# A change to a kernel

A Trainium2 kernel in raw Bass. Each change is traced through the code before it is run; then its result is given, and at the end why.

## The inputs

From the reference program:

~~~python
D_MODEL = 1024
BATCH = 1
SEQ = 1024
DEPTH = 1
CHUNK = 64
Q_BLOCK = 128
EPS = 1e-6
MIX_WIDTH = D_MODEL
SB_HEAD_DIM = 64
SB_HEADS = (MIX_WIDTH // 2) // SB_HEAD_DIM
SB_WIDTH = SB_HEADS * SB_HEAD_DIM
MLA_V = 64
MLA_HEADS = (MIX_WIDTH - SB_WIDTH) // MLA_V
MLA_WIDTH = MLA_HEADS * MLA_V
MLA_NOPE = 64
MLA_ROPE = 32
MLA_Q_RANK = 384
MLA_KV_RANK = 256
ROPE_THETA = 10000.0
IN_SPLITS = (SB_WIDTH, SB_WIDTH, SB_WIDTH, MLA_Q_RANK, MLA_KV_RANK, MLA_ROPE)
IN_WIDTH = sum(IN_SPLITS)
MEM_TOKENS = 256
MEM_HEADS = 4
MEM_HEAD_DIM = D_MODEL // MEM_HEADS
N_GROUPS = 4
EXPERTS_PER_GROUP = 4
N_EXPERTS = N_GROUPS * EXPERTS_PER_GROUP
EXPERT_TOP_K = 2
EXPERT_FF = 512
kernel_name = "hybrid_stickbreak_mla_mem_hmoe_layer"
~~~

The reference program's inputs, by name, type and shape:

~~~text
x: float32 [1, 1024, 1024]
mem: float32 [1, 256, 1024]
positions: int32 [1, 1024]
norm_mix_g: float32 [1024]
w_in: float32 [1024, 2208]
mla_q_norm_g: float32 [384]
w_uq: float32 [384, 768]
mla_kv_norm_g: float32 [256]
w_ukv: float32 [256, 1024]
mla_qn_g: float32 [64]
mla_qr_g: float32 [32]
mla_kn_g: float32 [64]
mla_kr_g: float32 [32]
sb_out_g: float32 [512]
mla_out_g: float32 [512]
w_o: float32 [1024, 1024]
norm_mem_g: float32 [1024]
mem_src_g: float32 [1024]
w_mq: float32 [1024, 1024]
w_mkv: float32 [1024, 2048]
mem_qhead_g: float32 [256]
mem_khead_g: float32 [256]
w_mo: float32 [1024, 1024]
norm_moe_g: float32 [1024]
w_group: float32 [1024, 4]
b_group: float32 [4]
w_router: float32 [1024, 16]
b_router: float32 [16]
w_gate: float32 [16, 1024, 512]
w_up: float32 [16, 1024, 512]
w_down: float32 [16, 512, 1024]
~~~

## The kernel

This version passes the check below. Parts that the changes do not touch are left out, as marked.

~~~python
import math
import numpy as np
import concourse.bass as bass
from concourse import mybir
from contextlib import ExitStack
F32 = mybir.dt.float32
F32R = mybir.dt.float32r
BF16 = mybir.dt.bfloat16
I32 = mybir.dt.int32
ACT = mybir.ActivationFunctionType
ALU = mybir.AluOpType
AX = mybir.AxisListType
P = 128
SEQ, DM, MEM = 1024, 1024, 256
T, DC, MT = SEQ // P, DM // P, MEM // P
EPS = 1e-6
HEADS, HD = 8, 64
PAIRS = HEADS // 2
NOPE, ROPE = 64, 32
QK = NOPE + ROPE
HALF = ROPE // 2
QR, KVR = 384, 256
SBW = HEADS * HD
MLA0 = 3 * SBW
MLAW = QR + KVR + ROPE
THETA = 10000.0
MH, MHD = 4, 256
NG, EG = 4, 4
NE, FF = NG * EG, 512
FC = FF // P
GRP = 4
UNITS = {"sb": [(p, g) for g in (1, 0) for p in range(PAIRS)], "mla": [(p, g) for g in (0, 1) for p in range(PAIRS)]}
N_UNITS = 2 * PAIRS
ROWS = 2 * GRP
SLOTS = (2 * SEQ) // P + NE
TAB = SLOTS + 2
PARTS = 4
BIG = 64.0
class Steps:
    def __init__(self, eng, own):
        self.eng, self.own, self.counts, self.last = eng, own, {}, None
    def __call__(self, ins, sem=None):
        sem = self.own if sem is None else sem
        self.counts[sem.name] = self.counts.get(sem.name, 0) + 1
        ins.then_inc(sem, 1)
        self.last = (sem, self.counts[sem.name])
    def settle(self):
        self.eng.wait_ge(*self.last)
def blocks(kind, u):
    return GRP * (UNITS[kind][u][1] + 1)
GROUPS = (("w_v", 2 * SBW, SBW), ("w_q", 0, SBW), ("w_k", SBW, SBW), ("w_cq", MLA0, QR), ("w_ckv", MLA0 + QR, KVR + ROPE),
          ("w_mk0", 0, 512), ("w_mk1", 512, 512), ("w_mv0", 1024, 512), ("w_mv1", 1536, 512))
IN_GROUPS = 5
MO = len(GROUPS)
N_PRODUCTS = (T,) * IN_GROUPS + (MT, MT, 4, 4, 2 * DC)
PRODUCTS = [(g, i) for g, n in enumerate(N_PRODUCTS) for i in range(n)]
# ... lines 57 to 72 stand in the diff
               ("mla", 4): {j: (2 * j + 4, 2 * j + 5) for j in range(-1, 2)},
               ("mla", "last short"): {j: (2 * j + 2, 2 * j + 3) for j in range(3)}}
def plan(table, kind, u):
    return table[kind, "last short" if kind == "mla" and u == PAIRS - 1 else blocks(kind, u)]
def late_heads(u, j):
# ... lines 78 to 85 stand in the diff
        for half in range(n):
            rounds.append(((kind, key, half), engine))
    for t in range(T):
        add("x", t, "dve")
    add("last_values", 0, "act", 1)
    for i in range(T):
        add("cq", i, "act", 1)
    for i in range(T - 3):
        add("ckv", i, "act", 1)
    for m in range(MT):
        add("mem", m, "dve")
    for i in range(T - 3, T):
        add("ckv", i, "act", 1)
    for m in range(MT):
        add("mk", m, "act")
    for u in range(N_UNITS):
        for j in range(blocks("sb", u)):
            for a in range(2):
                rounds.append((("sb", u, j, a), "act"))
    for i in range(T - 1):
        add("kf", i, "act")
        add("qf", i, "act")
    for u in range(N_UNITS):
        for j in range(blocks("mla", u)):
            for a in range(2):
                rounds.append((("mla", u, j, a), "act"))
            if late_heads(u, j):
                add(late_heads(u, j), T - 1, "act")
    for j in range(T):
        if j == T - 1:
            add("hT", 0, "dve")
        add("stats", j, "dve", 1)
    for j in range(T - 1):
        add("mqT", j, "act")
        add("hT", j + 1, "dve")
        if j >= 1:
            add("tT", j - 1, "act")
        add("pT", j, "dve")
        if j >= 1:
            add("router", j - 1, "act", 1)
            if j < T - 2:
                add("logits", j - 1, "dve", 1)
    add("mqT", T - 1, "act")
    add("logits", T - 3, "dve", 1)
    add("pT", T - 1, "dve")
    for j in (T - 2, T - 1):
        add("tT", j, "act")
        add("router", j, "dve", 1)
    add("rank", 0, "dve", 1)
    return rounds
def moe_layer(nc, x, mem, positions, norm_mix_g, w_in, mla_q_norm_g, w_uq, mla_kv_norm_g, w_ukv,
              mla_qn_g, mla_qr_g, mla_kn_g, mla_kr_g, sb_out_g, mla_out_g, w_o, norm_mem_g,
              mem_src_g, w_mq, w_mkv, mem_qhead_g, mem_khead_g, w_mo, norm_moe_g, w_group, b_group,
              w_router, b_router, w_gate, w_up, w_down, out, debug=None):
    ROUNDS = transposition_rounds()
    ROUND = {key: i for i, (key, _) in enumerate(ROUNDS)}
    LAST = {(kind, u): ROUND[kind, u, blocks(kind, u) - 1, 1] for kind in ("sb", "mla") for u in range(N_UNITS)}
# ... lines 143 to 148 left out
    mkT_dram = nc.dram_tensor("mkT_spill", [P, DC * MEM], F32).ap()
    mvo_dram = nc.dram_tensor("mv_times_w_mo_spill", [P, DC * DM], F32).ap()
    v_dram = nc.dram_tensor("value_rows_behind_a_zero_row", [SEQ + 1, SBW], F32).ap()
    tn_dram = nc.dram_tensor("tn_rows", [SEQ, DM], F32).ap()
    ctx = ExitStack()
    with ctx:
        def sem(name):
            return ctx.enter_context(nc.semaphore(name))
        def small(name, shape, dt=F32):
            return ctx.enter_context(nc.sbuf_tensor(name, shape, dt))
        ARENA = 50720
        arena = small("arena", [P, ARENA])
        base = nc.sbuf_base - 4 * ARENA
        def over(name, dt, at, *dims):
            assert at + math.prod(dims) <= ARENA
            return nc.alloc_sbuf_tensor_at(name, [P, *dims], dt, offset=base + 4 * at)
        psum = ctx.enter_context(nc.psum_tensor("psum", [P, 8, 512], F32))
        def cut(at, *dims):
            n = math.prod(dims)
            assert at + n <= ARENA
            v = arena[:, at:at + n]
            if len(dims) == 2:
                v = v.rearrange("p (a b) -> p a b", a=dims[0])
            elif len(dims) == 3:
                v = v.rearrange("p (a b c) -> p a b c", a=dims[0], b=dims[1])
            return v
        junk = cut(50176, 544)
        junk_b = junk.bitcast(BF16)
        mixT = cut(8192, DC, SEQ)
        hn = (over("hn_high", F32R, 0, DC, SEQ), over("hn_rest", F32R, 8192, DC, SEQ))
        XIN = 4
        xin = cut(32768, XIN, DM)
        mem_in = cut(21504, MT, DM)
        w_raw, w_split = [], []
        for g, (name, _, n) in enumerate(GROUPS):
            at = 24576 if g % 2 else 16384
            w_raw.append(cut(at, DC, n))
            w_split.append((over(name + "_high", F32R, at + DC * n, DC, n), over(name + "_rest", F32R, at, DC, n)))
        cn_q = cut(30720, 2, QR)
        cn_kv = cut(23552, 2, KVR)
        mn = (over("mn_high", F32R, 0, DC, MEM), over("mn_rest", F32R, 2048, DC, MEM))
        k_raw = cut(4096, MT, DM)
        mkT0 = cut(6144, DC, MEM)
        mvT = cut(14336, DC, MEM)
        mvo0 = cut(8192, DC, DM)
        wmo_sb = cut(25600, 3, 2, DM)
        qT = cut(32768, PAIRS, SEQ)
        kT = cut(36864, PAIRS, SEQ)
        v_sb = cut(40960, T, SBW)
        cT = cut(45056, 5, SEQ)
        v_ahead = cut(45056, T, SBW)
        v_last = cut(49152, SBW)[0:T, :]
# ... lines 201 to 219 stand in the diff
        v_mla = cut(32768, T, SBW)
        w_q = cut(12288, 3, HEADS * QK)
        w_kv = ((cut(14592, 512), cut(15104, 512)), (cut(15616, 512), junk[:, 0:512]))
        sq_q = cut(36864, 2, HEADS, QK)
# ... lines 224 to 230 stand in the diff
                for a in range(2):
                    if b == 0 and r in (0, 3):
                        p_short[r, a, b] = cut(39424 + (P * GRP if r == 0 else 0) * 2 + P * (r + 1) * a, P * (r + 1))
                    else:
                        p_short[r, a, b] = cut(at, P * (r + 1))
                        at += P * (r + 1)
        def p_row(u, r, a):
            return p_long(u, r, a) if u >= PAIRS else p_short[r, a, u % 2]
        pT_sb = cut(48128, 4, 512)
        wo_raw = over("w_o_raw", F32, 0, DC, DM)
        wo_split = (over("w_o_high", F32R, 16384, DC, DM), over("w_o_rest", F32R, 0, DC, DM))
        wmq_raw = over("w_mq_raw", F32, 24576, DC, DM)
        wmq_split = (over("w_mq_high", F32R, 32768, DC, DM), over("w_mq_rest", F32R, 24576, DC, DM))
        mvo_raw = over("mvo_raw", F32, 0, DC, DM)
        mvo_split = (over("mvo_high", F32R, 16384, DC, DM), over("mvo_rest", F32R, 0, DC, DM))
        mix_split = (over("mix_high", F32R, 40960, 2, DC, P), over("mix_rest", F32R, 43008, 2, DC, P))
        mix_first = (over("mix_high_of_tile_0", F32R, 36864, DC, P), over("mix_rest_of_tile_0", F32R, 37888, DC, P))
        x_in = cut(45056, 2, DM)
        mix_sqs = (cut(38912, DC, P), cut(47104, DC, P))
        h1T = (over("h1T_high", F32R, 40960, DC, P), over("h1T_rest", F32R, 41984, DC, P))
        h1T_first = (h1T[0], over("h1T_rest_of_tile_0", F32R, 43008, DC, P))
        mq_sb = cut(43008, DM)
        mqT = cut(44032, DC, P)
        mp = cut(45056, MH, MEM)
        mpT = (over("mem_probs_high", F32R, 45056, DC, P), over("mem_probs_rest", F32R, 46080, DC, P))
        tn = mq_sb
        tT = mqT
        moe_g = cut(47104, DM)
        mkT1 = cut(48128, DC, MEM)
        h2 = mixT
        stage = (over("gate_stage", F32, 24576, DC, FF), over("up_stage", F32, 36864, DC, FF),
                 over("down_stage", F32, 0, FC, DM))
        split = ((over("gate_high", F32R, 28672, DC, FF), over("gate_rest", F32R, 32768, DC, FF)),
                 (over("up_high", F32R, 16384, DC, FF), over("up_rest", F32R, 20480, DC, FF)),
                 (over("down_high", F32R, 4096, FC, DM), over("down_rest", F32R, 40960, FC, DM)))
        xg = cut(45056, DM)
        xT = (over("rows_high", F32R, 46080, DC, P), over("rows_rest", F32R, 47104, DC, P))
        hrow = cut(48128, FF)
        hTe = (over("hidden_high", F32R, 48992, FC, P), over("hidden_rest", F32R, 49504, FC, P))
        mp_last = cut(40960, MH, MEM)
        eq, og, sel, sel2, o1, o2, o12 = (cut(40960 + T * EG * i, T, EG) for i in range(7))
        by_group = cut(41184, T * EG, NG)
        place = cut(41312, T, NE)
        picked = cut(41440, 2 * T, NE)
        mark = cut(41696, 2 * T, NE)
        ones_r = over("ones_rounded", F32R, 41984, P)[:, :]
        before_r = over("before_rounded", F32R, 42112, P)[:, :]
        marks = over("marks_of_both", F32R, 42240, T + 1, NE)[:, :, :]
        above = cut(42384, NE, T - 1)
        onehot = over("onehot", F32R, 42496, 2 * T, P)
        token_at = over("token_at", F32R, 44544, 2 * T, TAB)
        share_at = over("share_at", F32R, 48992, 2 * T, 2, TAB)
        ysb = cut(8192, DM)
        ident = small("ident", [P, P])
        before = small("before", [P, P])
# ... lines 286 to 378 left out
        s_t = sem("transposition_bank_full")
# ... lines 380 to 503 left out
        def scores_of(kind, n):
            if kind == "mla" and n < ROWS * PAIRS:
# ... lines 506 to 508 left out
        def _(sp):
            def rows(t):
                return slice(t * P, (t + 1) * P)
            def load_tile(n):
                if n >= XIN:
                    sp.wait_ge(s_t, ROUND[("x", n - XIN, 1)] + 1)
# ... lines 515 to 528 left out
            first = chunks(w_in, GROUPS[0][1], GROUPS[0][1] + SBW)
            for i in range(4):
                sp.dma_start(w_raw[0][:, 2 * i:2 * i + 2, :], first[:, 2 * i:2 * i + 2, :]).then_inc(s_w0[i], 16)
# ... lines 532 to 574 left out
            sp.wait_ge(s_te["act"], EMPTIED[ROUND[("mk", 1, 1)]][1])
# ... lines 576 to 589 left out
            for h in range(HEADS):
                sp.wait_ge(s_ms, ROWS * (PAIRS + h // 2 + 1))
# ... lines 592 to 630 left out
            last = sp.snap(n_slots - 1)
            with sp.Fori(0, last) as s:
# ... lines 633 to 642 left out
        def _(pool):
# ... lines 644 to 669 left out
            for n in range(ROWS * N_UNITS):
                u, r, a = row("sb", n)
                t = GRP * UNITS["sb"][u][1] + r
# ... lines 673 to 761 left out
        def _(act):
# ... lines 763 to 766 left out
            def empty(key, dst, src):
                i = ROUND[key]
                act.wait_ge(s_t, i + 1)
# ... lines 770 to 783 left out
            def input_high(key, dst):
                for half in range(2):
                    i = ROUND[(*key, half)]
                    act.wait_ge(s_t, i + 1)
# ... lines 788 to 814 left out
            def down_turned(kind, i):
                j = ROUND[(kind, i, 0)]
                act.wait_ge(s_t, j + 1)
                first, n = (0, 3) if kind == "cq" else (3, 2)
                for c in range(n):
                    do(act.activation(cT[:, first + c, i * P:(i + 1) * P], bank(j % 2)[:, c * P:(c + 1) * P], ACT.Copy,
                                      scale=gcq[:, first + c:first + c + 1]), s_te["act"] if c == n - 1 else None)
# ... lines 822 to 864 left out
            empty(("last_values", 0, 0), v_lastT.rearrange("p a b -> p (a b)"), bank(ROUND["last_values", 0, 0] % 2)[:, 0:PAIRS * T])
# ... lines 866 to 904 left out
                do(act.activation(dst[:, :, :].rearrange("p a b -> p (a b)"), src, ACT.Sin), s_rot)
            weight_high(8)
            def mem_key_turned(m):
                for half in range(2):
                    j = ROUND[("mk", m, half)]
                    act.wait_ge(s_t, j + 1)
                    src = bank(j % 2).rearrange("p (h c m) -> p h c m", h=2, c=2)
                    for c in range(2):
                        do(act.activation(mkT0[:, 4 * half + c:4 * half + 4:2, m * P:(m + 1) * P], src[:, :, c, :], ACT.Copy,
                                          scale=gmh[:, c:c + 1]), s_te["act"] if c else None)
            for m in range(MT):
                mem_key_turned(m)
            act.wait_ge(s_const, 1)
            do(act.activation(m2, tiny, ACT.Sigmoid))
            def take(n):
                u, r, a = row("sb", n)
                L = P * (GRP * UNITS["sb"][u][1] + r + 1)
                src = pair(1 + a)[:, 0:L]
                act.wait_ge(s_s, n + 1)
                if n >= FAILS:
                    act.wait_ge(s_w, n - FAILS + 1)
                do(act.activation(f_sb[:, n % FAILS, 0:L], src, ACT.Sigmoid, scale=-(HD ** -0.5)), s_f)
            def spread(kind, bufs, u, j, a, s_done):
                i = ROUND[kind, u, j, a]
                k = round_number(kind, u, j, a)
                lo = P * max(0, j - GRP * UNITS[kind][u][1])
                if k >= 4:
                    act.wait_ge(s_done, k - 3)
                empty((kind, u, j, a), bufs[:, k % 4, lo:512], bank(i % 2)[:, lo:512])
            def mvo_taken(n):
                act.wait_ge(s_pr, FIRST_OF[MO] + n + 1)
                do(act.activation(mvo0[:, n // 2, 512 * (n % 2):512 * (n % 2) + 512], mvo_bank(n), ACT.Copy), s_pc["act"])
            def attention(kind, bufs, s_done, one):
                for n in range(ROWS):
                    one(n)
                    if kind == "sb" and n >= 1:
                        mvo_taken(2 * n - 2)
                        mvo_taken(2 * n - 1)
                    if kind == "mla" and n in (1, 3):
                        up_turned("kf" if n == 1 else "qf", T - 2)
                if kind == "sb":
                    for i in (2 * DC - 2, 2 * DC - 1):
                        mvo_taken(i)
                for u in range(N_UNITS):
                    more = u + 1 < N_UNITS
                    steps = plan(ROW_STEPS, kind, u)
                    if kind == "mla" and not more:
                        act.wait_ge(s_mo, PAIRS)
                        mix_high_and_square(0)
                    if kind == "sb" and u == 0:
                        act.wait_ge(s_spill, 16)
                    for j in range(-1, blocks(kind, u)):
# ... lines 957 to 966 stand in the diff
                            c = 2 * (u - PAIRS) + (j == 5)
                            do(act.activation(wo_split[0][:, c, :], wo_raw[:, c, :], ACT.Copy, scale=gmix[:, c:c + 1]), s_woh)
            attention("sb", wT_sb, s_pv, take)
            do(act.activation(singles[:, 1:2], tiny, ACT.Exp))
            act.wait_ge(s_cr, 2)
            def up_turned(kind, i):
                for half in range(2):
                    j = ROUND[(kind, i, half)]
                    act.wait_ge(s_t, j + 1)
                    do(act.activation((mkT_h if kind == "kf" else mqT_h)[0:QK, 4 * half:4 * half + 4, i * P:(i + 1) * P],
                                      bank(j % 2)[0:QK, :].rearrange("p (a b) -> p a b", a=4), ACT.Copy,
                                      scale=gk96[0:QK, 0:1] if kind == "kf" else 1.0), s_te["act"])
            for i in range(T):
                if i < T:
                    rq, rkv = crst[:, i:i + 1], crst[:, T + i:T + i + 1]
                    qf, kf = qfs[i % 3], kfs[i % 3]
                    act.wait_ge(s_p3, 2 * i + 1)
                    if i >= 2:
                        act.wait_ge(s_red, i - 1)
                    if i >= 3:
                        act.wait_ge(s_t, ROUND[("kf", i - 3, 1)] + 1)
                    for half in range(2):
                        hs = slice(4 * half, 4 * half + 4)
                        kv = bank(6 + half).rearrange("p (a b) -> p a b", a=4)
                        do(act.activation(sq_k[:, i % 2, hs, :], kv[:, :, 0:NOPE], ACT.Square, scale=rkv))
                        do(act.activation(kf[:, hs, 0:NOPE], kv[:, :, 0:NOPE], ACT.Copy, scale=rkv))
                        do(act.activation(v_mla[:, i, 4 * half * HD:(4 * half + 4) * HD].rearrange("p (a b) -> p a b", a=4),
                                          kv[:, :, NOPE:NOPE + HD], ACT.Copy, scale=rkv), s_q3 if half else None)
                if i >= 2:
                    up_turned("kf", i - 2)
                if i < T:
                    act.wait_ge(s_p3, 2 * i + 2)
                    if i >= 3:
                        act.wait_ge(s_t, ROUND[("qf", i - 3, 1)] + 1)
                    for half in range(2):
                        hs = slice(4 * half, 4 * half + 4)
                        src = bank(4 + half)[:, 0:4 * QK].rearrange("p (a b) -> p a b", a=4)
                        do(act.activation(sq_q[:, i % 2, hs, :], src, ACT.Square, scale=rq))
                        do(act.activation(qf[:, hs, :], src, ACT.Copy, scale=rq), s_q3 if half else None)
                if i >= 2:
                    up_turned("qf", i - 2)
            def exps(n):
# ... lines 1009 to 1017 stand in the diff
                                  bias=nb[:, n % 4:n % 4 + 1], accum_out=rs[:, n % 4:n % 4 + 1]), s_e)
            def tile_of(j):
                return slice(ORDER[j] * P, (ORDER[j] + 1) * P)
            def mix_high_and_square(j):
                do(act.activation(mix_of(0, j), mixT[:, :, tile_of(j)], ACT.Copy), s_mxh)
                if j >= 1:
                    act.wait_ge(s_msq, j)
                do(act.activation(mix_sqs[min(j, 1)], mixT[:, :, tile_of(j)], ACT.Square), s_mxq)
            attention("mla", pT_sb, s_mpv, exps)
            def wide(key2, dst, sem_=None):
                for half in range(2):
                    i = ROUND[(*key2, half)]
                    act.wait_ge(s_t, i + 1)
                    do(act.activation(dst[:, 4 * half:4 * half + 4, :].rearrange("p a b -> p (a b)"), bank(i % 2), ACT.Copy),
                       sem_ if sem_ is not None else s_te["act"])
            def mean_square_of(j, to, sem_):
                do(act.activation(junk_b[:, 0:DM].rearrange("p (a b) -> p a b", a=DC), mixT[:, :, tile_of(j)],
                                  ACT.Square, scale=DM ** -0.5, accum_out=to), sem_)
                do.settle()
            def high(s, part, used, steps=range(PARTS)):
                n = (DC if part < 2 else FC) // PARTS
                act.wait_ge(s_st[part], 16 * s + 16)
                if used is not None:
                    act.wait_ge(used, s)
                for c in steps:
                    k = slice(n * c, n * c + n)
                    act.activation(split[part][0][:, k, :], stage[part][:, k, :], ACT.Copy).then_inc(s_hi[part], 1)
            act.wait_ge(s_t, LAST["mla", N_UNITS - 1] + 1)
            act.wait_ge(s_pos, 32)
            for j in range(T):
                act.wait_ge(s_mo, PAIRS if j < T - GRP else N_UNITS)
                if j >= 2:
                    act.wait_ge(s_om, 2 * (j - 1))
                if j >= 1:
                    mix_high_and_square(j)
                if j == 0:
                    act.wait_ge(s_mpv, prod_count("mla", N_UNITS - 1))
                if j >= 2:
                    act.wait_ge(s_h1, 2 * (j - 1))
                    mean_square_of(j - 2, mst[:, j - 2:j - 1], s_h1q)
                act.wait_ge(s_wmq[j], 16)
                do(act.activation(wmq_split[0][:, j, :], wmq_raw[:, j, :], ACT.Copy, scale=ghq[:, j:j + 1]), s_wqh)
            wide(("hT", 0), h1T[0], s_hth1)
            for j in (T - 2, T - 1):
                act.wait_ge(s_h1, 2 * (j + 1))
                mean_square_of(j, mst[:, j:j + 1], s_h1q)
            def query_squares(j, half):
                act.wait_ge((s_mqf, s_mq)[half], j + 1)
                for h in (2 * half, 2 * half + 1):
                    do(act.activation(junk_b[:, 0:MHD], pair(1)[:, MHD * h:MHD * (h + 1)], ACT.Square,
                                      scale=MHD ** -0.5, accum_out=m4[:, h:h + 1]))
# ... lines 1069 to 1091 left out
            for j in range(T - 1):
                if j >= 2:
                    act.wait_ge(s_t, ROUND[("router", j - 2, 0)] + 1)
# ... lines 1095 to 1110 left out
                if j >= 1:
                    i = ROUND["router", j - 1, 0]
                    if j >= 2:
                        act.wait_ge(s_t, ROUND["logits", j - 2, 0] + 1)
                    empty(("router", j - 1, 0), strips, bank(i % 2)[:, 0:P])
            act.wait_ge(s_t, ROUND[("router", T - 3, 0)] + 1)
# ... lines 1117 to 1131 left out
            act.wait_ge(s_t, ROUND[("router", T - 2, 0)] + 1)
# ... lines 1133 to 1170 left out
        def _(dve):
# ... lines 1172 to 1207 left out
            def input_rest(key, split_):
                for half in range(2):
                    i = ROUND[(*key, half)]
# ... lines 1211 to 1279 left out
            for i in range(T):
                taken(2, i, kT[:, i % 4, 512 * (i // 4):512 * (i // 4) + 512])
                if i == 0:
                    dve.wait_ge(s_va, 32)
                do(dve.tensor_tensor(v_sb[:, i, :], v_ahead[:, i, :], v_sb[:, i, :], ALU.subtract), s_vd)
                if i == 1:
                    weight_rest(3)
            weight_rest(4)
            rstds(4)
            dve.wait_ge(s_gcol, 16)
            weight_rest(5)
            for m in range(MT):
                input_rest(("mem", m), mn)
            weight_rest(6)
            weight_rest(7)
            dve.wait_ge(s_gain, 16 * GAINS)
            do(dve.memset(gk96[NOPE:QK, 0:1], 1.0))
            do(dve.tensor_tensor(gk96[0:NOPE, 0:1], gk96[0:NOPE, 0:1], gk96[0:NOPE, 1:2], ALU.mult))
            one(dve.tensor_tensor(gmh[:, 0:2], gmh[:, 0:2], gmh[:, 2:4], ALU.mult))
            dve.wait_ge(*copied(FIRST_OF[IN_GROUPS + 2] - 1))
            one(dve.tensor_scalar(mst[:, :], mst[:, :], EPS, None, ALU.add))
            rsqrt(rst[:, :], mst[:, :])
            for j in range(MT):
                c = slice(3 * T + MH * j, 3 * T + MH * j + MH)
                kv = k_raw[:, j, :].rearrange("p (a b) -> p a b", a=MH)
                do(dve.tensor_tensor(kv, kv, rst[:, c].unsqueeze(2).to_broadcast([P, MH, MHD]), ALU.mult), s_mkn)
            one(dve.tensor_copy(crst[:, :], rst[:, 0:3 * T]), s_cr)
            weight_rest(8)
            def mem_values_taken(g):
                for i in range(4):
                    m = FIRST_OF[g] + i
                    dve.wait_ge(s_pr, m + 1)
                    do(dve.tensor_copy(mvT[:, 4 * (g - 7) + i, :], product_bank(m)[:, 0:MEM]), s_pc["dve"])
            mem_values_taken(7)
            dve.wait_ge(s_rot, 2)
            one(dve.tensor_tensor(kr_all, kr_all, crst[:, 2 * T:3 * T].unsqueeze(2).to_broadcast([P, T, ROPE]), ALU.mult))
            one(dve.tensor_tensor(kr_all, kr_all, gk96[:, NOPE:QK].unsqueeze(1).to_broadcast([P, T, ROPE]), ALU.mult))
            rotate(kr_all, cos[:, :, :], sin[:, :, :])
            one(dve.tensor_copy(posf[:, :], pos_i[:, :]), s_cr)
            mem_values_taken(8)
            def out_rows(kind, u, s_prod, s_copied, chunk0):
                p, g = UNITS[kind][u]
                dve.wait_ge(s_prod, prod_count(kind, u))
                dst, src = mixT[:, chunk0 + p, 512 * g:512 * (g + 1)], bank(6 + u % 2)
                if kind == "sb":
                    last = v_lastT[:, p, GRP * g:GRP * g + GRP].unsqueeze(2).to_broadcast([P, GRP, P])
                    do(dve.tensor_tensor(dst.rearrange("p (a b) -> p a b", a=GRP), src.rearrange("p (a b) -> p a b", a=GRP),
                                         last, ALU.add), s_copied)
                else:
                    do(dve.tensor_copy(dst, src), s_copied)
            dve.wait_ge(s_te["act"], EMPTIED[ROUND["last_values", 0, 0]][1])
            for n in range(ROWS * N_UNITS):
# ... lines 1332 to 1338 stand in the diff
                    dve.wait_ge(s_t, LAST["sb", before_] + 1)
                do(dve.tensor_tensor_scan(w_row(u, r, a)[:, 0:L][:, ::-1], f_sb[:, n % FAILS, 0:L][:, ::-1],
                                          tiny.to_broadcast([P, L]), 1.0, ALU.mult, ALU.add), s_w)
                if u >= 2 and n % ROWS == 1:
                    if u == 2:
                        dve.wait_ge(s_vspill, 16 * DC)
                    out_rows("sb", u - 2, s_pv, s_o, 0)
            for u in range(N_UNITS - 2, N_UNITS):
                out_rows("sb", u, s_pv, s_o, 0)
            do.settle()
            do(dve.memset(mixT[:, 0:PAIRS, 0:1], 0.0))
            def head_sums(t, sem_):
                dve.wait_ge(s_q3, 2 * t + 2)
                do(dve.tensor_reduce(mst[:, 8:16], sq_q[:, t % 2, :, 0:NOPE], AX.X, ALU.add))
                do(dve.tensor_reduce(mst[:, 16:24], sq_q[:, t % 2, :, NOPE:QK], AX.X, ALU.add))
                one(dve.tensor_reduce(mst[:, 24:32], sq_k[:, t % 2, :, :], AX.X, ALU.add), sem_)
            def head_roots(t):
                head_sums(t, s_red)
                do(dve.tensor_scalar(mst[:, 8:16], mst[:, 8:16], 1.0 / NOPE, EPS, ALU.mult, ALU.add))
                do(dve.tensor_scalar(mst[:, 16:24], mst[:, 16:24], 1.0 / ROPE, EPS, ALU.mult, ALU.add))
                one(dve.tensor_scalar(mst[:, 24:32], mst[:, 24:32], 1.0 / NOPE, EPS, ALU.mult, ALU.add))
                rsqrt(rst[:, 8:32], mst[:, 8:32])
            def heads_made(t):
                qf, kf = qfs[t % 3], kfs[t % 3]
                def spread(c, n):
                    return rst[:, c:c + HEADS].unsqueeze(2).to_broadcast([P, HEADS, n])
                rope = qf[:, :, NOPE:QK]
                do(dve.tensor_tensor(qf[:, :, 0:NOPE], qf[:, :, 0:NOPE], spread(8, NOPE), ALU.mult))
                do(dve.tensor_tensor(kf[:, :, 0:NOPE], kf[:, :, 0:NOPE], spread(24, NOPE), ALU.mult))
                one(dve.tensor_tensor(rope, rope, spread(16, ROPE), ALU.mult))
                one(dve.tensor_tensor(rope, rope, gq96[:, NOPE:QK].unsqueeze(1).to_broadcast([P, HEADS, ROPE]), ALU.mult))
                rotate(rope, cos[:, t, :].unsqueeze(1).to_broadcast([P, HEADS, HALF]),
                       sin[:, t, :].unsqueeze(1).to_broadcast([P, HEADS, HALF]))
                do(dve.tensor_copy(kf[:, :, NOPE:QK], kr_all[:, t, :].unsqueeze(1).to_broadcast([P, HEADS, ROPE])), s_qkf)
            for t in range(T - 1):
                head_roots(t)
                heads_made(t)
            def maximum(n):
                u, r, a = row("mla", n)
                L = P * (GRP * UNITS["mla"][u][1] + r + 1)
                src = scores_of("mla", n)
                dve.wait_ge(s_ms, n + 1)
                one(dve.memset(src[0:64, L - 64:L], -1e30))
                one(dve.tensor_reduce(mx[:, n % 4:n % 4 + 1], src[:, 0:L], AX.X, ALU.max))
                do(dve.tensor_scalar(nb[:, n % 4:n % 4 + 1], mx[:, n % 4:n % 4 + 1], -(QK ** -0.5), None, ALU.mult), s_nb)
            def scale_rows(n):
                u, r, a = row("mla", n)
                L = P * (GRP * UNITS["mla"][u][1] + r + 1)
                dve.wait_ge(s_e, n + 1)
                one(dve.reciprocal(ri[:, n % 4:n % 4 + 1], rs[:, n % 4:n % 4 + 1]))
                probs = p_row(u, r, a)[:, 0:L]
                do(dve.tensor_scalar(probs, probs, ri[:, n % 4:n % 4 + 1], None, ALU.mult), s_pn)
            def w_o_rest(u):
                for c in range(2 * (u - PAIRS), 2 * (u - PAIRS) + 2):
# ... lines 1393 to 1411 left out
            for n in range(0, ROWS * PAIRS, 2):
# ... lines 1413 to 1421 left out
            for n in range(ROWS * PAIRS, ROWS * N_UNITS):
# ... lines 1423 to 1429 left out
                if n >= ROWS * (PAIRS + 2) and n % ROWS == 3:
                    w_o_rest(n // ROWS - 2)
            def rest(s, part, steps):
                n = (DC if part < 2 else FC) // PARTS
                for c in steps:
# ... lines 1435 to 1442 left out
            def turned_rest(key, dst, ready, n):
                for half in range(2):
                    i = ROUND[(*key, half)]
# ... lines 1446 to 1464 left out
            for j in range(T):
                if j == T - 1:
                    turned_rest(("hT", 0), h1T_first, s_hth1, 0)
                i_ = ROUND["stats", j, 0]
                dve.wait_ge(s_t, i_ + 1)
# ... lines 1470 to 1497 left out
            def moe_input(j):
# ... lines 1499 to 1501 left out
                if j + 1 < T:
                    dve.wait_ge(s_t, ROUND[("mqT", j + 1, 1)] + 1)
# ... lines 1504 to 1508 left out
            def logits(j):
                i = ROUND["logits" if j < T - 2 else "router", j, 0]
                dve.wait_ge(s_t, i + 1)
# ... lines 1512 to 1567 left out
            last = tile_of(T - 1)
            def last_h2(half):
# ... lines 1570 to 1574 left out
                one(dve.tensor_tensor(h2[:, v, last], bank(2 + half).rearrange("p (a b) -> p a b", a=4), h2[:, v, last],
# ... lines 1576 to 1578 left out
                do(dve.tensor_tensor(tn[:, 512 * half:512 * half + 512].rearrange("p (a b) -> p a b", a=4), h2[:, v, last],
# ... lines 1580 to 1619 left out
            j = ROUND[("rank", 0, 0)]
            dve.wait_ge(s_t, j + 1)
# ... lines 1622 to 1686 left out
            with dve.Fori(0, n_slots) as s:
                for half, full in enumerate((s_ua, s_ub)):
# ... lines 1689 to 1706 left out
        def _(pe):
            def begin(key):
                i = ROUND[key]
# ... lines 1710 to 1713 left out
            def turn(key, blocks):
# ... lines 1715 to 1720 left out
                mm.then_inc(s_t, 1)
            def product(dst, pairs_, sem_=None):
                n = len(pairs_)
                for i, (a, b) in enumerate(pairs_):
# ... lines 1725 to 1731 left out
            def split_product(dst, n, lhs, rhs, sem_=None, ks=None, ready=None):
                for k in (range(n) if ks is None else ks):
                    if ready is not None:
                        pe.wait_ge(s_wl, ready + k + 1)
                    for i, (a, b) in enumerate(((0, 0), (0, 1), (1, 0))):
# ... lines 1737 to 1739 left out
            def project(g, i, ks=range(DC)):
# ... lines 1741 to 1750 left out
                elif g in (7, 8):
# ... lines 1752 to 1769 left out
            def x_split(t):
                pe.wait_ge(s_te["dve"], EMPTIED[ROUND[("x", t, 1)]][1])
# ... lines 1772 to 1783 left out
            for p in range(PAIRS):
                mm = pe.transpose(dst[:, p * T:(p + 1) * T], v_last[:, p * P:(p + 1) * P], ident[0:T, 0:T])
            mm.then_inc(s_t, 1)
# ... lines 1787 to 1793 left out
            def mem_split(m):
                pe.wait_ge(s_te["dve"], EMPTIED[ROUND[("mem", m, 1)]][1])
# ... lines 1796 to 1830 left out
            def attention(kind, rows, bufs, s_full, s_free, s_ready, s_prod, s_copied, scores, value, between):
                def weigh(u, j):
                    p, g = UNITS[kind][u]
                    lo = P * max(0, j - GRP * g)
                    i = ROUND[kind, u, j, 1]
# ... lines 1836 to 1838 left out
                    for a in range(2):
                        k = round_number(kind, u, j, a)
                        pe.matmul(bank(6 + u % 2)[HD * a:HD * a + HD, lo:512], value(p, a, j), bufs[:, k % 4, lo:512],
                                  start=(j == 0), stop=(j == GRP * g + 3)).then_inc(s_prod, 1)
                def score(u, ks):
                    p, g = UNITS[kind][u]
                    rows_ = [(ROWS * u + k, *row(kind, ROWS * u + k)[1:]) for k in ks]
                    L = P * (GRP * g + rows_[0][1] + 1)
                    last, deep = rows_[-1][0], 2
                    if kind == "mla" and last <= ROWS * PAIRS:
                        deep = 3 if last == ROWS * PAIRS else 4
                    if last >= deep:
                        pe.wait_ge(s_free, last + 1 - deep)
                    if kind == "mla" and last == ROWS * PAIRS + ROWS - 2:
                        pe.wait_ge(s_te["act"], EMPTIED[ROUND["qf", T - 1, 1]][1])
                    for at in range(0, L, 512):
                        for n, r, a in rows_:
                            end = min(L, at + 512)
                            lhs, rhs = scores(p, a, GRP * g + r)
# ... lines 1858 to 1860 left out
                def scores_at(u, ks):
                    if u < N_UNITS:
                        for group in ([ks] if kind == "sb" else [(k,) for k in ks]):
# ... lines 1864 to 1868 left out
                for u in range(N_UNITS):
                    g, nj, steps = UNITS[kind][u][1], blocks(kind, u), plan(SCORE_STEPS, kind, u)
                    if -1 in steps:
                        scores_at(u + 1, steps[-1])
                    pe.wait_ge(s_ready, ROWS * (u + 1))
                    for j in range(nj):
                        r0 = max(0, j - GRP * g)
                        for a in range(2):
                            dst = begin((kind, u, j, a))
                            for r in range(r0, GRP):
                                mm = pe.transpose(dst[:, r * P:(r + 1) * P], rows(u, r, a)[:, j * P:(j + 1) * P], ident[:, :])
                            mm.then_inc(s_t, 1)
                        if j >= 1:
                            weigh(u, j - 1)
                        if kind == "mla" and late_heads(u, j):
                            pe.wait_ge(s_qkf, T)
                            turn_up(late_heads(u, j), T - 1)
                        if j in steps:
                            scores_at(u + 1, steps[j])
                    if kind == "sb":
# ... lines 1889 to 1897 left out
            pe.wait_ge(s_te["act"], EMPTIED[ROUND[("mk", MT - 1, 1)]][1])
# ... lines 1899 to 1904 left out
            attention("sb", w_row, wT_sb, s_s, s_f, s_w, s_pv, s_o,
# ... lines 1906 to 1939 left out
            pe.wait_ge(s_te["act"], EMPTIED[ROUND[("qf", GRP - 1, 1)]][1])
# ... lines 1941 to 1943 left out
            def split_half(dst, n, lhs, w, cols, ks, sem_=None, ready=None):
                for k in ks:
                    if ready is not None:
                        pe.wait_ge(ready, k + 1)
                    for i, (a, b) in enumerate(((0, 0), (0, 1), (1, 0))):
# ... lines 1949 to 1956 left out
            first, second = slice(0, 512), slice(512, 1024)
            pe.wait_ge(s_e, 8 * HEADS)
            for j in range(T):
# ... lines 1960 to 1963 left out
                for part in range(2):
# ... lines 1965 to 1969 left out
                    for half in range(2):
                        split_half(out_pair(n)[:, 512 * half:512 * half + 512], 4, lhs, wo_split, (first, second)[half],
                                   range(4 * part, 4 * part + 4), s_om if half else None,
                                   s_wol if j == 0 and half == 0 else None)
                    if part == 0:
                        pe.wait_ge(s_msq, j + 1)
                        dst = begin(("stats", j, 0))
                        for c in range(2):
                            product(dst[:, c:c + 1], [(mix_sum[:, c, :], ones[:, 0:1])], s_t if c else None)
            def split_done(kind, j, half):
                pe.wait_ge(s_te["dve"], EMPTIED[ROUND[(kind, j, half)]][1])
            def whole(pair_, lhs, w, sem_, kind, j, ready=None, last=range(4, DC), first_sem=None):
                split_done(kind, j, 0)
                split_half(bank(2 * pair_), DC, lhs, w, first, range(4), None, ready)
                split_done(kind, j, 1)
                split_half(bank(2 * pair_), DC, lhs, w, first, range(4, DC), first_sem, ready)
                split_half(bank(2 * pair_ + 1), DC, lhs, w, second, range(4))
                if last:
                    split_half(bank(2 * pair_ + 1), DC, lhs, w, second, last, sem_)
            def route_in_strips(j):
                dst = begin(("router", j, 0))
                for half in range(2):
                    pe.wait_ge(s_te["act"], EMPTIED[ROUND[("tT", j, half)]][1])
# ... lines 1993 to 1997 left out
                mm.then_inc(s_t, 1)
            def add_strips(j):
                pe.wait_ge(s_te["act"], EMPTIED[ROUND["router", j, 0]][1])
                if j == 0:
                    pe.wait_ge(s_cho, P // STRIP - 1)
                product(begin(("logits", j, 0))[:, 0:NG + NE], [(strips, choose)], s_t)
            def route(j):
                dst = begin(("router", j, 0))
                for half in range(2):
                    pe.wait_ge(s_te["act"], EMPTIED[ROUND[("tT", j, half)]][1])
                    for k in range(4 * half, 4 * half + 4):
                        mm = pe.matmul(dst[:, 0:NG + NE], tT[:, k, :], wr[:, k, :], start=(k == 0), stop=(k == DC - 1))
                mm.then_inc(s_t, 1)
# ... lines 2011 to 2017 left out
            def memory_scores(j):
# ... lines 2019 to 2022 left out
                pe.wait_ge(s_te["act"], EMPTIED[ROUND[("mqT", j, 1)]][1])
# ... lines 2024 to 2031 left out
            for j in range(T - 1):
# ... lines 2033 to 2040 left out
                split_half(bank(3), DC, h1T, wmq_split, second, range(4, DC), s_mq)
# ... lines 2042 to 2050 left out
            split_half(bank(6), DC, mpT, mvo_split, first, range(4))
# ... lines 2052 to 2054 left out
            split_half(bank(6), DC, mpT, mvo_split, first, range(4, 6))
            memory_scores(T - 1)
            split_half(bank(6), DC, mpT, mvo_split, first, range(6, DC))
            split_half(bank(7), DC, mpT, mvo_split, second, range(DC), s_mop)
# ... lines 2059 to 2062 left out
            split_half(bank(2), DC, mpT, mvo_split, first, range(4))
            split_done("pT", T - 1, 1)
            split_half(bank(2), DC, mpT, mvo_split, first, range(4, DC), s_half)
            route(T - 2)
            split_half(bank(3), DC, mpT, mvo_split, second, range(DC), s_mop)
# ... lines 2068 to 2078 left out
            mm.then_inc(s_t, 1)
# ... lines 2080 to 2100 left out
            pe.wait_ge(s_te["dve"], EMPTIED[ROUND[("rank", 0, 0)]][1])
# ... lines 2102 to 2105 left out
            with pe.Fori(0, n_slots) as s:
# ... lines 2107 to 2112 left out
                for half, full in enumerate((s_ua, s_ub)):
# ... lines 2114 to 2155 left out
~~~

## The check

Each version is built for the chip and then run in the instruction-level simulator with its race detector on. The run must end, and the outputs must be finite and agree with the reference within bounds. A version can fail by a data race, a semaphore race, a deadlock, NaN or inf, wrong values, a read of memory that it has not written, or a refusal by the build. The simulator fills memory that was never written with NaN and refuses most reads of bytes that still belong to an earlier tile.

## Change 1, to the kernel above

~~~diff
--- before.py
+++ after.py
@@ -57,16 +57,16 @@
 FIRST_OF = [PRODUCTS.index((g, 0)) for g in range(len(N_PRODUCTS))] + [len(PRODUCTS)]
 COPIED_BY = ("dve", "act", "dve", "act", "act", "act", "act", "dve", "dve", "act")
 ORDER = [*range(T)]
-FIRST = {"sb": 1, "mla": 0}
+LONG_ROWS = (3, 2, 0, 1)
 def row(kind, n):
     u, k = divmod(n, ROWS)
-    first = 1 if kind == "sb" or u < PAIRS else 0
-    return u, (k // 2 + first) % GRP, k % 2
+    r = (k // 2 + 1) % GRP if kind == "sb" or u < PAIRS else LONG_ROWS[k // 2]
+    return u, r, k % 2
 ROW_STEPS = {("sb", 8): {-1: (0, 1), 0: (2,), 2: (3,), 3: (4,), 4: (5,), 5: (6,), 6: (7,)},
              ("sb", 4): {-1: (0, 1), 0: (2, 3), 1: (4, 5), 2: (6, 7)},
              ("mla", 8): {j: (j,) for j in range(8)},
              ("mla", 4): {j: (2 * j + 2, 2 * j + 3) for j in range(-1, 3)},
-             ("mla", "last short"): {j: (2 * j, 2 * j + 1) for j in range(4)}}
+             ("mla", "last short"): {-1: (0,), 0: (1,), 1: (2, 3), 2: (4, 5), 3: (6, 7)}}
 SCORE_STEPS = {("sb", 8): {0: (2, 3), 3: (4, 5), 5: (6, 7)},
                ("sb", 4): {0: (2, 3), 1: (4, 5), 2: (6, 7)},
                ("mla", 8): {j: (j + 1,) for j in range(1, 7)},
@@ -78,8 +78,8 @@
     return ("kf", "qf")[j] if u == PAIRS - 1 and j in (0, 1) else None
 def round_number(kind, u, j, a):
     return sum(2 * blocks(kind, v) for v in range(u)) + 2 * j + a
-def last_row(kind, r):
-    return r == (FIRST[kind] + GRP - 1) % GRP
+def last_row(r):
+    return r == 0
 def transposition_rounds():
     rounds = []
     def add(kind, key, engine, n=2):
@@ -201,19 +201,19 @@
         v_lastT = junk[:, 512:512 + PAIRS * T].rearrange("p (a b) -> p a b", a=PAIRS)
         FAILS = 6
         f_sb = cut(0, FAILS, SEQ)
-        def row_buffers(kind, first, second):
+        def row_buffers(first, second):
             bufs = {}
             for b, at in ((0, first), (1, second)):
                 for r in range(GRP):
                     n = P * (GRP + r + 1)
-                    if b == 0 or not last_row(kind, r):
+                    if b == 0 or not last_row(r):
                         for a in range(2):
                             bufs[r, a, b] = cut(at, n)
                             at += n
             def at_row(u, r, a):
-                return bufs[r, a, 0 if last_row(kind, r) else u % 2]
+                return bufs[r, a, 0 if last_row(r) else u % 2]
             return at_row
-        w_row = row_buffers("sb", 16384, 25600)
+        w_row = row_buffers(16384, 25600)
         wT_sb = cut(6144, 4, 512)
         mqT_h = cut(16384, HEADS, SEQ)
         mkT_h = cut(24576, HEADS, SEQ)
@@ -224,7 +224,10 @@
         sq_k = cut(38400, 2, HEADS, NOPE)
         qfs = (cut(41216, HEADS, QK), cut(41984, HEADS, QK), cut(39424, HEADS, QK))
         kfs = (cut(42752, HEADS, QK), cut(43520, HEADS, QK), cut(40192, HEADS, QK))
-        p_long = row_buffers("mla", 36864, 43520)
+        LONG_AT = {(3, 0): 36864, (2, 0): 38912, (0, 0): 40704, (1, 0): 42752, (3, 1): 44288, (2, 1): 46336}
+        def p_long(u, r, a):
+            n = P * (GRP + r + 1)
+            return cut(LONG_AT[r, u % 2 if r >= 2 else 0] + n * a, n)
         p_short, at = {}, 44288
         for b in range(2):
             for r in range(GRP):
@@ -957,10 +960,10 @@
                         if j >= 0:
                             for a in range(2):
                                 spread(kind, bufs, u, j, a, s_done)
-                        if kind == "mla" and j >= 0 and late_heads(u, j):
-                            up_turned(late_heads(u, j), T - 1)
-                        for k in steps.get(j, ()) if more else ():
+                        for i, k in enumerate(steps.get(j, ()) if more else ()):
                             one(ROWS * (u + 1) + k)
+                            if kind == "mla" and i == 0 and j >= 0 and late_heads(u, j):
+                                up_turned(late_heads(u, j), T - 1)
                         if kind == "mla" and u >= PAIRS and j in (2, 5):
                             if u == PAIRS and j == 2:
                                 act.wait_ge(s_wo, 16)
@@ -1009,9 +1012,10 @@
                 u, r, a = row("mla", n)
                 L = P * (GRP * UNITS["mla"][u][1] + r + 1)
                 act.wait_ge(s_nb, n + 1)
-                before_ = u - 1 if u >= PAIRS and last_row("mla", r) else u - 2
-                if before_ >= 0:
-                    act.wait_ge(s_t, LAST["mla", before_] + 1)
+                if u > PAIRS and r < 2:
+                    act.wait_ge(s_t, ROUND["mla", u - 1, GRP + r, 1] + 1)
+                elif u >= 2:
+                    act.wait_ge(s_t, LAST["mla", u - 2] + 1)
                 if n >= 4:
                     act.wait_ge(s_pn, n - 3)
                 do(act.activation(p_row(u, r, a)[:, 0:L], scores_of("mla", n)[:, 0:L], ACT.Exp, scale=QK ** -0.5,
@@ -1332,7 +1336,7 @@
                 u, r, a = row("sb", n)
                 L = P * (GRP * UNITS["sb"][u][1] + r + 1)
                 dve.wait_ge(s_fm, n + 1)
-                before_ = u - 1 if last_row("sb", r) else u - 2
+                before_ = u - 1 if last_row(r) else u - 2
                 if n == ROWS:
                     dve.wait_ge(s_pr, len(PRODUCTS))
                 if before_ >= 0:
~~~

### Trace

1. The hunks in order.
 - Constants: `FIRST` goes. `row` gives mla units u >= 4 the order `LONG_ROWS = (3, 2, 0, 1)`. The ACT plan `("mla", "last short")` becomes `{-1: (0,), 0: (1,), 1: (2, 3), 2: (4, 5), 3: (6, 7)}`. `SCORE_STEPS` is unaltered.
 - `last_row` loses its kind and tests r == 0.
 - `row_buffers` now serves sb only.
 - `p_long` uses `LONG_AT`, words 36864 to 48128.
 - ACT attention loop: the late `up_turned` follows the first `one` of the step.
 - `exps`: new `s_t` waits for reused row buffers.
 - DVE sb loop: `last_row(r)` only.

2. sb side. The old `FIRST["sb"]` was 1, so (1 + 3) % 4 = 0, and `last_row` gave r == 0. The new test is the same. `row("sb", n)` still gives (k // 2 + 1) % 4. `w_row` starts at 16384 and 25600 as before. Nothing alters.

3. `LONG_AT` by size, two heads each.
 - r=3: 2 x 1024, so (3,0) is 36864..38912 and (3,1) is 44288..46336.
 - r=2: 2 x 896, so (2,0) is 38912..40704 and (2,1) is 46336..48128.
 - r=0: 2 x 640, 40704..41984.
 - r=1: 2 x 768, 42752..44288.
 There is no overlap, and `pT_sb` starts at 48128. The hole 41984..42752 is exactly `qfs[1]`, which holds tile 7 (7 % 3 = 1). Legal space.

4. Do row writes of u=4 hit live `kfs[1]` (43520..44288, tile 7)? That is r=1, k=6,7, done at j=3 of u=3. ACT has run `up_turned("kf", 7)` at j=0, whose `act.wait_ge(s_t, j + 1)` follows PE's transposes of kf. Closed. Row r=0 (k=4,5 at j=2) covers `qfs[0]` and the tail of `kfs[2]`, tiles 6 and 5, turned earlier in ACT's order. Row r=2 at j=1 covers short row (3,·,0) from 39424, last used by u=2; `elif u >= 2` waits for `LAST["mla", 2]`. Closed.
 The squares `sq_q[1]` (37632..38400) and `sq_k[1]` (38912..39424) of tile 7 are read by DVE in lines left out; `exps(32)` waits for `s_nb` 33, and whether tile 7's reductions come before that on DVE is not printed. Left open.

5. Reuse in u=5..7. Row r=0 of u=5 waits for `ROUND["mla", 4, 4, 1]`. Row tile 4 is transposed for blocks j=0..4 only, since `r0 = max(0, j - 4)`. So j=4, a=1 is its last reader; r=1 ends at j=5. Steps `("mla", 8)` run k=4 at j=4 and k=6 at j=6, after `spread` of that j, so no cycle. Rows 3 and 2 alternate and wait for `LAST` of u-2. `mix_high_and_square(0)` writes 36864..38912 at the start of u=7; u=6's last `spread` has already waited for `s_t` of (6, 7, 1). Closed.

6. Deadlock over the new ACT order in u=3? At j=-1 ACT runs `exps(32)`. PE's `score` for n=32 has deep 3 and waits for `s_free` 30; n=33 waits for 32. Both are satisfied by exps of u<=3, done during ACT's u=2. At j=0: spread, `exps(33)`, `up_turned("kf")`. PE at j=0: two transposes, turn kf, then scores 34 (needs 33) and 35 (needs 34). At j=1 ACT runs spread, `exps(34)`, `up_turned("qf")`, `exps(35)`; PE then scores 36 (35) and 37 (36). Scores 38 and 39 need 37 and 38, given by `exps(36)` and `exps(37)` at j=2. No cycle in the printed lines.

7. Which inputs do those scores read? `UNITS["mla"]` has g=1 for u=4. For k=0, `row` gives r = `LONG_ROWS[0]` = 3, so `lhs, rhs = scores(p, a, GRP * g + r)` asks for query tile 7, and L = 128 * (4 + 3 + 1) = 1024, which takes keys of tile 7 too. The same holds for k=1. Under the old order k=0,1 had r=0: tile 4, L=640.

8. Who writes tile 7 of `mqT_h` and `mkT_h`? The printed preliminary turns are `range(T - 1)` in `transposition_rounds`, and tile 7 comes as `add(late_heads(u, j), T - 1, "act")`, with `late_heads` nonempty only for u=3, j in (0, 1). So keys of tile 7 land after PE's `turn_up` at j=0, and queries after j=1.

9. When is n=32 scored? `SCORE_STEPS["mla", "last short"]` is `{j: (2 * j + 2, 2 * j + 3) for j in range(3)}`: k=2,3 at j=0, 4,5 at j=1, 6,7 at j=2. k=0,1 belong to a call left out. Could that call come after the late turns? `exps(32)` needs `s_nb` 33, thus the score n=32, and ACT runs it before `spread` of (3, 0, 0). PE's kf turn follows transposes of j=0 in two banks, and the qf turn is after the transposes of j=1, whose results ACT takes behind `exps(32)` and `exps(33)`. The `s_ms` count also requires 0,1 to precede 2,3 at j=0. Between `turn_up` at j=0 and `scores_at(u + 1, steps[0])` no other score call stands. So n=32,33 precede both late turns in PE's order.

10. Is a wait there to hold it? The only one is `if kind == "mla" and last == ROWS * PAIRS + ROWS - 2`, last = 38, k=6, for `EMPTIED[ROUND["qf", T - 1, 1]]`. Under the old order k=6 was r=3, which needed tile 7. Now k=6 is r=1, tile 5, and k=0,1, the rows that need it, are six rows ahead. Nothing holds them. Had such a wait been before them, ACT could not reach `up_turned`, so the printed order excludes it.

11. What do those reads return? `mqT_h` is 16384..24576 and `mkT_h` 24576..32768. Those words held `w_raw`, `w_split` and the sb rows, so they are written and probably finite. The later overwrite of tile 7 by ACT waits for `s_t` from turns that PE issues after these matmuls; the Trainium skill's tensor engine page states that MATMULs complete in program order. That makes the overwrite ordered after the read rather than a race. The softmax subtracts its maximum, so stale finite numbers give finite but wrong probabilities for query tile 7, heads 0 and 1, which flow through `mixT` into the output.

12. Forecast. Buffers, reuse waits and step order hold where printed. The certain fault is that rows n=32,33 are scored with tile 7 of queries and keys not yet in place, on every schedule. Expected result: finite wrong values in the last 128 tokens. A race report from the stale bytes is a lesser possibility.

Verdict before the run: it gives wrong values (chance of passing: 4 in 100).

### Result

The version read memory that it had not written, or went out of bounds.

~~~text
RuntimeError: Attempt to read data for sbuf tensor arena (id: 6) accessed memory that's potentially conflicting with
  - w_mv0_rest_66 (line 164, 
~~~

## Trying a fix

Steps 7 to 10 found it. `w_mv0_rest` covers words 24576 to 28672 of `arena`, so the message fits stale tile 7 of `mkT_h`, heads 0 to 3; its text is cut. Unit 4 needs row 3 at k=6, where the existing wait stands; later units keep `LONG_ROWS`.

~~~diff
--- before.py
+++ after.py
@@ -61,5 +61,5 @@
 def row(kind, n):
     u, k = divmod(n, ROWS)
-    r = (k // 2 + 1) % GRP if kind == "sb" or u < PAIRS else LONG_ROWS[k // 2]
+    r = (k // 2 + 1) % GRP if kind == "sb" or u < PAIRS else k // 2 if u == PAIRS else LONG_ROWS[k // 2]
     return u, r, k % 2
 ROW_STEPS = {("sb", 8): {-1: (0, 1), 0: (2,), 2: (3,), 3: (4,), 4: (5,), 5: (6,), 6: (7,)},
~~~

Rows n=32 to 37 read tiles 4 to 6, and n=38 waits for tile 7; n=40 and later follow it. The early `exps(32)` and `exps(33)` fill 40704 to 41984, clear of the tile 7 squares and `qfs[1]`. Row 1 comes after the turn of `kfs[1]`, rows 2 and 3 later still. Units 5 to 7 keep their reuse waits. The risk is a left-out load over the moved buffers after unit 7, or a left-out dependency on row order. Chance of passing: 80 in 100.

The patched version passed the check.

The run confirms that moving row 3 of unit 4 back to k=6,7 cures the fault; the patched version was not run on a chip. It gives up the new order for unit 4 only. "heads 0 to 3" is too wide: `w_row` and `wmo_sb` start at 25600 and cover tile 7's keys of heads 1 to 3, so only head 0's 25472..25600 still fit the named tensor. The patched version keeps `LONG_ROWS` for units 5 to 7 and passed with it; the loads over the moved buffers are in left-out lines, so for them only the run speaks.

## Why change 1 failed

The deciding rules are the code's own order of writing and reading, and the check's stated refusal to read bytes of an earlier tile. Before the change the wait at n=38 stood ahead of the first row of u=4 that needed tile 7. A chip would be harmed too (not run): by the code, the matmuls would use stale keys and queries.

The trace in hindsight. Steps 7 to 10 reached the cause; step 11 went wrong on how it would show. It says "Those words held `w_raw`, `w_split` and the sb rows, so they are written and probably finite", and never asks which tensor owned the exact words. `over(name + "_rest", ...)` makes a tensor apart from `arena`. Working out head 0's slice of tile 7, 24576 + 896 = 25472 to 25600, against `w_row`'s second start at 25600 would have shown the gap. Step 12 then forecast wrong values.

Step 5 also misstates a range. Of the printed words, `mix_high_and_square(0)` puts its squares in `mix_sqs[0]`, 38912..39936, and `mix_high_of_tile_0` is only 36864..37888. The wait by u=6's last `spread` covers those as well, so its conclusion stands. The matter left open in step 4 is not shown as a fault by any run; in the patched version `exps(32)` and `exps(33)` write clear of those squares, and rows 3 and 2, which cover them, come after the late turns of tile 7.

To carry over. When rows are reordered, check that each row's inputs are in place at its new position, and that a wait tied to a fixed row number still precedes the row that needs it. For a read that comes too early, compute the exact words and their last owner before choosing between wrong values and a refused read.
